# A change to a kernel

A Trainium2 kernel in raw Bass. Each change is traced through the code before it is run; then its result is given, and at the end why.

## The inputs

From the reference program:

~~~python
D_MODEL = 2048
BATCH = 1
SEQ = 512
DEPTH = 1
DEC_BATCH = 8
DEC_SEQ = 4
PAST_LEN = 4096
PAGE_SIZE = 128
MIX_A = D_MODEL // 2
MIX_B = D_MODEL - MIX_A
GDN_HEADS = 8
GDN_DK = MIX_A // GDN_HEADS
GDN_DV = MIX_A // GDN_HEADS
QK_W = GDN_HEADS * GDN_DK
QKV_W = 2 * QK_W + GDN_HEADS * GDN_DV
CONV_W = 4
CHUNK = 64
POOL_WINDOWS = (2, 4, 8, 16)
POOL_GROUPS = len(POOL_WINDOWS)
POOL_CH = MIX_B // POOL_GROUPS
POOL_BUF = max(POOL_WINDOWS) - 1
N_MEM = 256
X_HEADS = 4
X_HEAD_DIM = D_MODEL // X_HEADS
EPS = 1e-6
COL_ZA = QKV_W
COL_A = COL_ZA + GDN_HEADS * GDN_DV
COL_B = COL_A + GDN_HEADS
COL_U = COL_B + GDN_HEADS
COL_ZB = COL_U + MIX_B
IN_COLS = COL_ZB + MIX_B
kernel_name = "hymba_gdn_pool_memxattn_step"
_drawn_inputs = setup_inputs
def setup_inputs(seed: int = 0) -> dict:
    key = jax.random.key(seed)
    ks = jax.random.split(key, 26)
    f32 = jnp.float32
    n_l = DEPTH
    def nrm(k, shape, scale):
        return jax.random.normal(k, shape, f32) * scale
    def gain(k, shape):
        return 1.0 + 0.02 * jax.random.normal(k, shape, f32)
    dt = jnp.exp(jax.random.uniform(ks[11], (n_l, GDN_HEADS), f32, math.log(1e-3), math.log(1e-1)))
    dt_bias = dt + jnp.log(-jnp.expm1(-dt))
    a_log = jnp.log(jax.random.uniform(ks[12], (n_l, GDN_HEADS), f32, 1.0, 16.0))
    return {
        "x_prompt": nrm(ks[0], (BATCH, SEQ, D_MODEL), 1.0),
        "x_sample": nrm(ks[1], (DEC_BATCH, DEC_SEQ, D_MODEL), 1.0),
        "mem_prompt": nrm(ks[2], (BATCH, N_MEM, D_MODEL), 1.0),
        "cache_mem_k": nrm(ks[3], (n_l, DEC_BATCH, N_MEM, X_HEADS, X_HEAD_DIM), 1.0),
        "cache_mem_v": nrm(ks[4], (n_l, DEC_BATCH, N_MEM, X_HEADS, X_HEAD_DIM), 1.0),
        "state_delta": nrm(ks[5], (n_l, DEC_BATCH, GDN_HEADS, GDN_DK, GDN_DV), 0.1),
        "state_conv": nrm(ks[6], (n_l, DEC_BATCH, CONV_W - 1, QKV_W), 1.0),
        "state_pool": nrm(ks[7], (n_l, DEC_BATCH, POOL_BUF, MIX_B), 1.0),
        "norm_mix": gain(ks[8], (n_l, D_MODEL)),
        "w_in": nrm(ks[9], (n_l, D_MODEL, IN_COLS), D_MODEL ** -0.5),
        "conv_w": nrm(ks[10], (n_l, CONV_W, QKV_W), CONV_W ** -0.5),
        "a_log": a_log,
        "dt_bias": dt_bias,
        "gdn_norm": gain(ks[13], (n_l, GDN_DV)),
        "pool_w": nrm(ks[14], (n_l, POOL_GROUPS, POOL_CH, POOL_CH), POOL_CH ** -0.5),
        "pool_scale": gain(ks[15], (n_l, MIX_B)),
        "w_out": nrm(ks[16], (n_l, D_MODEL, D_MODEL), D_MODEL ** -0.5),
        "norm_mem": gain(ks[17], (n_l, D_MODEL)),
        "norm_cross": gain(ks[18], (n_l, D_MODEL)),
        "w_cq": nrm(ks[19], (n_l, D_MODEL, D_MODEL), D_MODEL ** -0.5),
        "w_ck": nrm(ks[20], (n_l, D_MODEL, D_MODEL), D_MODEL ** -0.5),
        "w_cv": nrm(ks[21], (n_l, D_MODEL, D_MODEL), D_MODEL ** -0.5),
        "w_co": nrm(ks[22], (n_l, D_MODEL, D_MODEL), D_MODEL ** -0.5),
        "norm_final": gain(ks[23], (D_MODEL,)),
    }
def setup_inputs(seed=0):
    import zlib
    import numpy as np
    out = dict(_drawn_inputs(seed))
    spreads = {}
    factors = {'gdn_norm': 7.543,
     'pool_scale': 8.0,
     'norm_mem': 2.824,
     'norm_cross': 8.0,
     'norm_final': 2.868}
    for name, (base, spread) in spreads.items():
        noise = np.random.default_rng([zlib.crc32(name.encode()), seed]).standard_normal(out[name].shape)
        drawn = base * np.exp(spread * noise) if base else spread * noise
        out[name] = jnp.asarray(drawn.astype(out[name].dtype))
    for name, factor in factors.items():
        out[name] = (out[name] * factor).astype(out[name].dtype)
    return out
~~~

## The kernel

This version passes the check below. Parts that the changes do not touch are left out, as marked.

~~~python
from contextlib import ExitStack
from dataclasses import dataclass
import numpy as np
import concourse.bass as bass
from concourse import mybir
F32 = mybir.dt.float32
F32R = mybir.dt.float32r
ALU = mybir.AluOpType
ACT = mybir.ActivationFunctionType
AX_X = mybir.AxisListType.X
P = 128
D = 2048
KT = D // P
SEQ = 512
NB, NT = 8, 4
NS = NB * NT
TOK = SEQ + NS
# ... lines 18 to 20 left out
XH, XD = 4, 512
# ... lines 22 to 48 left out
T32 = 32
# ... lines 50 to 88 left out
        self.sem, self.left_at = sem, left_at
# ... lines 90 to 93 left out
        self.wait, self.run = wait, run
def build(nc, t):
    with ExitStack() as ctx:
        ARENA, ARENA_END = 16512, 229344
        def sem(name):
            return ctx.enter_context(nc.semaphore(name))
        def put(name, shape, dtype, at):
            return nc.alloc_sbuf_tensor_at(name, [P] + list(shape), dtype, offset=ARENA + 4 * at)
        def area(start, end):
            pos = [start]
            def take(name, shape, dtype=F32):
                n = int(np.prod(shape))
                o = put(name, shape, dtype, pos[0])
                pos[0] += -(-n // 8) * 8
                assert pos[0] <= end, (name, pos[0], end)
                return o
# ... lines 110 to 112 left out
        M_HIGH = M_RAW + 4 * D
        M_A = M_HIGH + 2 * D
        M_B = M_A + 2 * KT * TOK
        M_C = M_B + KT * TOK
        M_END = (ARENA_END - ARENA) // 32 * 8
        raw = [put(f"w_raw{i}", [KT, P], F32, M_RAW + i * D) for i in range(4)]
        low = [put(f"w_low{i}", [KT, P], F32R, M_RAW + i * D) for i in range(4)]
        high = [put(f"w_high{i}", [KT, P], F32R, M_HIGH + i * D) for i in range(2)]
# ... lines 121 to 123 left out
        a_hi = put("a_hi", [KT, TOK], F32R, M_A)
        a_lo = put("a_lo", [KT, TOK], F32R, M_A + KT * TOK)
# ... lines 126 to 132 left out
        M_HIMIX = M_END - KT * TOK
# ... lines 134 to 140 left out
        xT_d = nc.dram_tensor("xT_scratch", [KT, P, TOK], F32, kind="Internal").ap()
        x2_d = nc.dram_tensor("x2_scratch", [CH, P, D], F32, kind="Internal").ap()
        x2s_d = nc.dram_tensor("x2s_scratch", [NS, KT, 4, NS], F32, kind="Internal").ap()
        kvT_d = nc.dram_tensor("kvT_scratch", [2 * KT, P, MEM], F32, kind="Internal").ap()
        keysT_d = nc.dram_tensor("keysT_scratch", [NB, P, KT, MEM], F32, kind="Internal").ap()
# ... lines 146 to 156 left out
        pj_read = sem("pj_read")
# ... lines 158 to 162 left out
        def source(stage, j, q, v=False):
            if stage == "mem":
                return (w_cv if v else w_ck)[:, KW * q:KW * q + KW, bass.ds((j - 4 if v else j) * 512, 512)]
            if stage == "head":
                return w_in[:, :, bass.ds(j * P + q * MIX, P)]
            if stage == "pool":
                return w_in[:, :, bass.ds(j * 256 + (COL_ZB if q < 2 else COL_U) + (q % 2) * P, P)]
            if stage == "co":
                return w_co[:, KW * j:KW * j + KW, q * 512:(q + 1) * 512]
            return {"out": w_out, "cq": w_cq}[stage][:, :, bass.ds(j * 512 + q * P, P)]
        def load_ahead(sp, stage, j, q, v=False):
# ... lines 174 to 205 left out
        def multiply(pe, stage, j, q, xh, xl, n_tok=TOK, steps=None):
# ... lines 207 to 209 left out
            at_least(pe, pj_read, 4 * FIRST["head"] - 4 if is_first(j) and stage == "head" and q == 0 else w - 1)
            parts = [(0, HALF), (HALF, HALF)] if n_tok == TOK else [(0, n_tok)]
            for k in range(KT):
                for m, (wt, x) in enumerate(((high[q % 2], xh), (high[q % 2], xl), (low[q], xh))):
                    for b, (o, n) in enumerate(parts):
                        if m == 2 and b == len(parts) - 1:
                            for step in steps.get(k, ()):
                                if isinstance(step, Tiles):
                                    step.wait(pe)
                        mm = pe.matmul(pj[:, 2 * (q % 2) + b, 0:n], wt[:, k, :], x(k, o, n),
                                       start=(k == 0 and m == 0), stop=(k == KT - 1 and m == 2))
                if k == KT - 1:
                    mm.then_inc(tile_done, 1)
                for step in steps.get(k, ()):
# ... lines 224 to 226 left out
        def product(q, n_tok=TOK):
            return pj[:, 2 * (q % 2):2 * (q % 2) + 2, 0:HALF] if n_tok == TOK else pj[:, 2 * (q % 2), 0:n_tok]
        def halves(x):
            return x.rearrange("p (b n) -> p b n", b=2)
        hm_hi = put("hm_hi", [KT, MEM], F32R, M_B)
        hm_lo = put("hm_lo", [KT, MEM], F32R, M_B + KT * MEM)
        vrow = put("vrow", [3, P], F32, M_A)
        scrow = put("scrow", [QKV], F32, M_W)
        sct = put("sct", [3, HEADS, NB, 3], F32, M_END - 3 * HEADS * NB * 3)
        take = area(M_W, M_END - 576)
        xin = [take(f"xin{i}", [D]) for i in range(2)]
        xst = take("xst", [D])
        xsm = put("xsm", [D], F32, M_A + KT * TOK)
        xts = take("xts", [KT, P])
        kts = take("kts", [4, MEM])
        diag, rbc = take("diag", [P]), take("rbc", [P])
        xs_cols = put("xs_cols", [KT, P], F32, M_W + 2 * D)
# ... lines 244 to 289 left out
        def x_take_high(act, c, slot, part, dst, lo, rows, g0):
            act.wait_ge(x_turned, c + 1)
            for m in range(4):
                k = 4 * part + m
                a = act.activation(dst[:, k, bass.ds(lo, rows)], dk[:, slot % 3, m * rows:(m + 1) * rows], ACT.Copy,
                                   scale=gain[:, g0 + k:g0 + k + 1])
            a.then_inc(x_high, 1)
        def x_take_low(dve, nhigh, slot, part, hi, dst, lo, rows, g0):
            dve.wait_ge(x_high, nhigh + 1)
            for m in range(4):
                k = 4 * part + m
                a = dve.scalar_tensor_tensor(dst[:, k, bass.ds(lo, rows)], dk[:, slot % 3, m * rows:(m + 1) * rows],
                                             gain[:, g0 + k:g0 + k + 1], hi[:, k, bass.ds(lo, rows)].bitcast(F32),
# ... lines 303 to 334 left out
        def sp_mem(sp):
# ... lines 336 to 343 left out
            for j in range(MEM_GROUPS):
                for q in range(4):
# ... lines 346 to 354 left out
                    if q == 2 and 1 <= j <= 5:
# ... lines 356 to 363 left out
                        sp.dma_start(xT_d[:, :, j * P - P:j * P - P + x_block(j)].rearrange("k p r -> p k r"),
# ... lines 365 to 370 left out
        def store_natural(sp, g):
            dst = (t["mem_k_prompt"] if g < KEY_GROUPS else t["mem_v_prompt"])[0, 0].rearrange("(m p) h d -> p m (h d)", p=P)
            sp.wait_ge(pj_read, 4 * g + 4)
            sp.dma_start(dst[:, :, bass.ds((g % KEY_GROUPS) * 512, 512)], mst[:]).then_inc(mst_stored, 16)
# ... lines 375 to 377 left out
        def turn_natural(g, i):
            def step(pe):
                pe.wait_ge(pj_read, 4 * g + 4)
# ... lines 381 to 391 left out
        def multiply_mem(pe, j, q, steps):
            w = 4 * j + q
            pe.wait_ge(hi_cast, w + 1)
            if q == 0:
                at_least(pe, pj_read, 4 * j - 4)
            u = 0
            for wt, xs in ((high_wide[q % 2], (hm_hi, hm_lo)), (low_wide[q], (hm_hi,))):
                if len(xs) == 1:
                    pe.wait_ge(lo_split, w + 1)
                for k in range(KW):
                    for x in xs:
# ... lines 403 to 407 left out
                        for step in steps.get(u, ()):
                            step(pe)
                        u += 1
        def multiply_first(pe, third, fourth, fifth):
            pe.wait_ge(hi_cast, 1)
            for m in range(2):
                pe.wait_ge(x_bank, (1, 3)[m])
                for k in range(KW):
                    for x in (hm_hi, hm_lo):
                        pe.matmul(pj[:, m, :], x[:, k, m * P:(m + 1) * P], high_wide[0][:, k, :], start=(k == 0 and x is hm_hi), stop=False)
# ... lines 418 to 425 left out
        def pe_mem(pe):
            pe.wait_ge(const_loaded, 16)
            pe.wait_ge(mem_gain_loaded, 16)
            pe.transpose(dk[:, 3, 0:KT], vrow[0:KT, 2, :], ident[0:KT, 0:KT]).then_inc(vec_turned, 1)
# ... lines 430 to 484 left out
        def take_natural(eng, g, m):
# ... lines 486 to 493 left out
            a.then_inc(pj_read, 2)
        def act_mem(act):
            act.preload_act_table_set("sqrt_and_others")
            act.dma_start(vrow[0:KT, 2, :], t["norm_mem"].rearrange("o (k p) -> (o k) p", p=P)).then_inc(mem_gain_loaded, 16)
# ... lines 498 to 533 left out
        def dve_mem(dve):
            dve.wait_ge(vec_turned, 1)
            dve.tensor_copy(gain[:, G_MEM:G_MEM + KT], dk[:, 3, 0:KT]).then_inc(vec_ready, 1)
            dve.wait_ge(vec_ready, 1)
            def vectors(dve):
                dve.wait_ge(vec_turned, 2)
                dve.tensor_copy(gain[:, 0:G_MEM], dk[:, 3, 0:G_MEM])
                dve.tensor_copy(gain[:, G_MEM + KT:NGAIN], dk[:, 3, G_MEM + KT:NGAIN])
# ... lines 542 to 597 left out
        take = area(M_DELTA, M_ROWS)
# ... lines 599 to 629 left out
        take = area(M_B + 10 * TOK, M_B + 16 * TOK)
# ... lines 631 to 639 left out
        mixo = put("mixo", [KT, TOK], F32, M_B)
# ... lines 641 to 683 left out
        take = area(M_W + 4096, M_W + 8192)
        ab_raw = take("ab_raw", [KT, 16])
        ab_f = take("ab_f", [KT, 64])
        ab = take("ab", [KT, P], F32R)
        AB_HIGH, AB_LOW = slice(0, 64), slice(64, P)
        take = area(M_B, M_B + 10 * TOK)
# ... lines 690 to 696 left out
        def sp_rows(sp, q):
            if q is None:
# ... lines 699 to 717 left out
        def pe_rows(pe):
            pe.wait_ge(ab_low, 1)
            pe.wait_ge(vec_ready, 3)
            for k in range(KT):
                for m, x in enumerate((a_hi, a_lo)):
                    for b in range(2):
                        mm = pe.matmul(dk[:, b, 0:HALF], ab[:, k, :], x[:, k, b * HALF:(b + 1) * HALF],
                                       start=(k == 0 and m == 0), stop=(k == KT - 1 and m == 1))
# ... lines 726 to 750 left out
        def dve_rows(dve, q):
# ... lines 752 to 758 left out
            if q == "halves":
                dve.wait_ge(ab_done, 1)
                step(dve.tensor_copy(halves(r_w[0:64, :]), dk[AB_LOW, 0:2, 0:HALF]))
                step(dve.tensor_tensor(halves(r_h[0:64, :]), dk[AB_HIGH, 0:2, 0:HALF], halves(r_w[0:64, :]), ALU.add))
            if q == 1:
                x, e, w, l, g, u = (r[H_, :] for r in (r_x, r_e, r_w, r_l, r_g, r_h))
                dve.wait_ge(rowa, 6)
                step(dve.tensor_scalar(w, e, 1.0, None, ALU.add))
                step(dve.tensor_scalar(g, w, 1.0, None, ALU.is_equal))
                step(dve.scalar_tensor_tensor(u, w, -1.0, g, ALU.add, ALU.add))
                step(dve.reciprocal(u, u))
                dve.wait_ge(rowa, 7)
                step(dve.tensor_tensor(l, l, g, ALU.add))
                step(dve.tensor_tensor(l, l, u, ALU.mult))
                step(dve.tensor_tensor(l, l, e, ALU.mult))
                step(dve.scalar_tensor_tensor(l, x, 0.0, l, ALU.max, ALU.add))
                step(dve.tensor_scalar(g, l, head_col[H_, 3:4], None, ALU.mult))
            if q == "sums":
                src, dst = r_g[H_, :], r_h[H_, :]
                for s in (1, 2, 4, 8, 16, 32, 64, 128):
                    if s < 128:
                        a, b = (r[:, 0:SEQ].rearrange("p (c n) -> p c n", c=CH) for r in (src, dst))
                        dve.tensor_copy(b[:, :, 0:s], a[:, :, 0:s])
                        dve.tensor_tensor(b[:, :, s:P], a[:, :, s:P], a[:, :, 0:P - s], ALU.add)
# ... lines 783 to 787 left out
                    if s < NT:
                        last = dve.tensor_tensor(b[:, :, s:NT], a[:, :, s:NT], a[:, :, 0:NT - s], ALU.add)
# ... lines 790 to 816 left out
        def pool_ext(pool, h, q):
# ... lines 818 to 823 left out
            pool.tensor_copy(ext_sample(ext)[:, :, 0:3], sct[:, q, bass.ds(h, 1), :, :]).then_inc(ext_state, 1)
        def pool_last(pool, h, q):
            pool.wait_ge(pj_read, 4 * (8 + h) + q + 1)
# ... lines 827 to 829 left out
        def act_take(act, h, q):
            act.wait_ge(tile_done, 4 * (8 + h) + q + 1)
            if q == 3:
                at_least(act, vz_silu, h)
                act.activation(halves(zraw[:]), product(q), ACT.Copy).then_inc(pj_read, 1)
# ... lines 835 to 839 left out
            act.activation(ext_sample(ext)[:, :, 3:CSEG],
                           pj[:, b + 1, SEQ - HALF:HALF].rearrange("p (b t) -> p b t", b=NB), ACT.Copy).then_inc(pj_read, 1)
# ... lines 842 to 852 left out
        def sp_st(sp, h, q):
            sp.wait_ge(st_ready, 3 * h + q + 1)
            c = bass.ds((h + 1) * P + (q * MIX - P), P)
            sp.dma_start(t["conv_prompt"][0, 0, :, c], st[0:3, q, 0, :]).then_inc(st_stored, 16)
            sp.dma_start(t["conv_sample"].rearrange("o b j n -> (o b j) n")[:, c], st[0:24, q, 1, :]).then_inc(st_stored, 16)
        def dve_conv(dve, h, q):
            if q == 0:
                at_least(dve, conv_done, 3 * h)
                dve.tensor_copy(hw[:], convw[:, :, :, bass.ds(h, 1)].rearrange("p j g o -> p j (g o)")).then_inc(hw_ready, 1)
                dve.wait_ge(hw_ready, h + 1)
            dve.wait_ge(pj_read, 4 * (8 + h) + q + 1)
# ... lines 864 to 866 left out
            for j in range(1, 4):
                dve.wait_ge(conv_step, 9 * h + 3 * q + j)
                a = dve.scalar_tensor_tensor(y, ext[:, j:j + YN], hw[:, j, q:q + 1], y, ALU.mult, ALU.add)
                a.then_inc(conv_step if j < 3 else conv_done, 1)
        def act_delta(act, n, q, cast, rows, late_take=lambda: None):
# ... lines 872 to 878 left out
            if q == 0:
# ... lines 880 to 888 left out
                act.wait_ge(pj_read, 4 * (8 + n) + 4)
# ... lines 890 to 941 left out
            if q == 3:
# ... lines 943 to 949 left out
                act.activation(halves(rno), dk[:, 0:2, 0:HALF], ACT.Ln, scale=1.0 / P, bias=eps_col).then_inc(oln_done, 1)
# ... lines 951 to 957 left out
        def substitute(eng, n):
            for j in range(BLK - 1):
# ... lines 960 to 963 left out
                eng.tensor_tensor(xs[:, :, j + 1:BLK], xs[:, :, j + 1:BLK], xt[:, :, j + 1:BLK], ALU.add).then_inc(sub_step, 1)
        def start_columns(eng):
            eng.tensor_copy(xs[:], cst[:, C_E16:C_E16 + BLK].unsqueeze(1).to_broadcast([P, CH + 1, BLK])).then_inc(sub_step, 1)
        def dve_delta(dve, n, q, split, conv):
            if q == 0:
                if is_first(n):
# ... lines 970 to 980 left out
                dve.tensor_copy(hc[:, :, 0:4], cols[:, :, 0:4, bass.ds(n, 1)].rearrange("p q b o -> p q (b o)"))
                dve.tensor_copy(hc[S_, :, 4:5], cols[S_, :, 4, bass.ds(n, 1)]).then_inc(hc_ready, 1)
# ... lines 983 to 993 left out
            if q == 1:
# ... lines 995 to 1003 left out
                dve.tensor_reduce(comp[:, 0:CH, :], fold[:].rearrange("p c (a i) -> p c i a", i=BLK), AX_X, ALU.add)
                dve.tensor_reduce(comp[S_, CH, :], us[S_, :].rearrange("p (a i) -> p i a", i=BLK), AX_X, ALU.add).then_inc(comp_ready, 1)
# ... lines 1006 to 1027 left out
            if q == 2:
                dve.wait_ge(tu_done, NLEV * n + 1)
                dve.tensor_tensor(u32[:], u32[:], dk[:, 1, 0:CH * T32].rearrange("p (c n) -> p c n", c=CH), ALU.add).then_inc(u_next, 1)
# ... lines 1031 to 1034 left out
            if q == 3:
                for c in range(CH):
                    if c > 0:
                        dve.wait_ge(ks_done, 3 * n + c)
                        dve.scalar_tensor_tensor(rr[:], dk[:, 0, 0:P], hc[:, 3, c:c + 1], vb[:, c, :], ALU.mult,
                                                 ALU.add).then_inc(r_ready, 1)
# ... lines 1041 to 1056 left out
                    else:
                        dve.scalar_tensor_tensor(sst[:, c % 2, :], sst[:, (c + 1) % 2, :], gcb[:, c * P + P - 1:c * P + P],
                                                 dk[:, 2, 0:P], ALU.mult, ALU.add).then_inc(s_ready, 1)
                dve.wait_ge(os_done, n + 1)
                dve.tensor_tensor(os_, qs_, dk[:, 2, P:P + NS], ALU.add).then_inc(os_ready, 1)
                dve.wait_ge(sup_done, n + 1)
                dve.wait_ge(s0_scaled, n + 1)
                dve.tensor_tensor(s0[:].rearrange("p (r b) n -> p r (b n)", r=2), s0[:].rearrange("p (r b) n -> p r (b n)", r=2),
                                  dk[:, 0:2, :], ALU.add).then_inc(s0_new, 1)
# ... lines 1066 to 1072 left out
                o = mixo[:, bass.ds(n, 1), :].rearrange("p o n -> p (o n)")
# ... lines 1074 to 1128 left out
        def pe_delta(n):
            chunk = lambda x, c: x[:, c * P:(c + 1) * P]
            def norms(pe):
                if is_first(n):
# ... lines 1133 to 1137 left out
                for i in range(4):
                    for part in (sq_high, sq_low):
                        mm = pe.matmul(dk[:, i, 0:HALF], ones_r[:], part[:, i // 2, (i % 2) * HALF:(i % 2 + 1) * HALF],
                                       start=part is sq_high, stop=part is sq_low)
# ... lines 1142 to 1277 left out
            def o_norm(pe):
                pe.wait_ge(sq_split.sem, sq_split.at(4 * n + 4))
                pe.wait_ge(s0_new, n + 1)
                for b in range(2):
                    for part in (sqo_high, sqo_low):
                        mm = pe.matmul(dk[:, b, 0:HALF], ones_r[:], part[:, b * HALF:(b + 1) * HALF],
                                       start=part is sqo_high, stop=part is sqo_low)
# ... lines 1285 to 1300 left out
        def sp_delta(sp, n, q):
            if q == 0:
# ... lines 1303 to 1305 left out
                for i, o in enumerate((gcb, betab)):
                    sp.dma_start(o[:], row_d[i, bass.ds(n, 1), :].to_broadcast([P, TOK])).then_inc(row_loaded, 16)
                at_least(sp, s0_stored, 16 * n)
                sp.dma_start(s0[:], t["state_delta"][0, :, bass.ds(n, 1), :, :].rearrange("b o k v -> k (b o) v")).then_inc(s0_loaded, 16)
        def sp_delta_out(sp, n):
            sp.wait_ge(s_ready, 4 * n + 4)
            sp.dma_start(t["delta_prompt"][0, 0, bass.ds(n, 1), :, :].rearrange("o k v -> k (o v)"), sst[:, 1, :]).then_inc(s_stored, 16)
            sp.wait_ge(s0_new, n + 1)
            sp.dma_start(t["delta_sample"][0, :, bass.ds(n, 1), :, :].rearrange("b o k v -> k (b o) v"), s0[:]).then_inc(s0_stored, 16)
# ... lines 1315 to 1321 left out
        def is_first(h):
            return isinstance(h, int) and h == 0
        def sp_heads(sp):
            def body(h):
                for q in range(4):
                    load_ahead(sp, "head", h, q)
                    if is_first(h):
# ... lines 1329 to 1339 left out
                    if q == 3 and not is_first(h):
                        sp_delta_out(sp, h - 1)
            loop_heads(sp, body, True)
        def act_heads(act):
            def body(h):
                for q in range(4):
# ... lines 1346 to 1350 left out
                    if is_first(h):
# ... lines 1352 to 1363 left out
                    if q != 3 and (is_first(h) or q != 1):
# ... lines 1365 to 1369 left out
        def dve_heads(dve):
            def body(h):
                for q in range(4):
# ... lines 1373 to 1377 left out
                    if is_first(h):
                        if q == 1:
                            dve_rows(dve, "halves")
# ... lines 1381 to 1393 left out
        def pool_heads(pool):
            pool_rows(pool)
            def body(h):
                for q in range(4):
# ... lines 1398 to 1400 left out
                    if is_first(h):
                        last()
                    if is_first(h) and q == 3:
# ... lines 1404 to 1411 left out
                    if is_first(h):
# ... lines 1413 to 1416 left out
        def pe_heads(pe):
            def body(h):
                steps = delta_steps(h - 1) if not is_first(h) else [
# ... lines 1420 to 1426 left out
        take = area(M_W, M_DELTA)
# ... lines 1428 to 1431 left out
        take = area(M_DELTA, M_HIMIX)
        pw = take("pw", [2, 2, P])
        take = area(M_ROWS, M_END)
# ... lines 1435 to 1437 left out
        mix_hi = put("mix_hi", [KT, TOK], F32R, M_HIMIX)
        mix_lo = put("mix_lo", [KT, TOK], F32R, M_B)
# ... lines 1440 to 1446 left out
        take = area(M_DELTA + 2 * 2 * P, M_HIMIX + 6 * TOK)
# ... lines 1448 to 1487 left out
        def sp_pool(sp):
            def body(g):
                first = is_first(g)
                for q in range(4):
# ... lines 1492 to 1494 left out
                    if q == 0:
# ... lines 1496 to 1499 left out
                        sp.dma_start(spool[0:NB * BUF, :], t["state_pool"].rearrange("o b j n -> (o b j) n")[:, bass.ds(g * 256, 256)]).then_inc(spool_loaded, 16)
# ... lines 1501 to 1521 left out
        def act_pool(act):
            def body(g):
                first = is_first(g)
                for q in range(4):
# ... lines 1526 to 1551 left out
                    if q < 2:
                        act.activation(halves(mixo[:, 8 + 2 * g + q, :]), product(q), ACT.Silu).then_inc(pj_read, 1)
# ... lines 1554 to 1562 left out
                    act.activation(u_sample(ux)[:, :, 0:BUF],
                                   pj[:, b, HALF:HALF + NB * BUF].rearrange("p (b j) -> p b j", b=NB), ACT.Copy).then_inc(pj_read, 1)
# ... lines 1565 to 1589 left out
        def dve_windows(dve, g, i):
            n = 2 * g + i
            dve.wait_ge(pj_read, 4 * (16 + g) + 2 + i + 1)
            src = ux[:]
            for m in range(g + 1):
                dst = (us_a, us_b)[m % 2][:]
                lo = (2 << m) - 1
                dve.tensor_tensor(dst[:, lo:UN], src[:, lo:UN], src[:, lo - (1 << m):UN - (1 << m)], ALU.add).then_inc(win_step, 1)
# ... lines 1598 to 1612 left out
        def dve_map(dve, g):
            dve.wait_ge(pooled, g + 1)
            for d in range(2):
                o = halves(mixo[:, 8 + 2 * g + d, :])
# ... lines 1617 to 1652 left out
        def pool_ucol(pool, g, i):
            pool.wait_ge(pj_read, 4 * (16 + g) + 2 + i + 1)
# ... lines 1655 to 1675 left out
        def pe_pool(pe):
            def body(g):
                first = is_first(g)
# ... lines 1679 to 1683 left out
                for q in range(4):
# ... lines 1685 to 1689 left out
                    if q >= 2:
                        pe.wait_ge(spool_loaded, 16 * g + 16)
                        pe.wait_ge(pj_read, w - 1)
                        pe.transpose(pj[:, 2 * (q % 2), HALF:HALF + NB * BUF], spool[0:NB * BUF, (q - 2) * P:(q - 1) * P],
                                     ident[0:NB * BUF, 0:NB * BUF]).then_inc(spool_turned, 1)
                    multiply(pe, "pool", g, q, tokens(a_hi), tokens(a_lo), TOK, steps[q])
            body(0)
# ... lines 1697 to 1707 stand in the diff
        x2_turned, xs_turned, x2s_stored = (sem(n) for n in ("x2_turned", "xs_turned", "x2s_stored"))
        xs_t = [put(f"xs_t{i}", [4, NS], F32, M_W - 272 + i * 4 * NS) for i in range(2)]
        assert take.pos[0] + 1536 <= M_HIMIX
        kin_late = put("kin_late", [BLOCKS, P], F32, take.pos[0])
        kout_late = [put("kout_late0", [2, BLOCKS, T32], F32, take.pos[0] + BLOCKS * P),
# ... lines 1713 to 1723 left out
                b, h = divmod(2 * POOL_UNITS + i - 1, XH)
                keys_in(sp, kin_late, b, h * XD, k_late_loaded, quarters)
        def dve_keys_late(dve, i):
            if 1 < i <= OUT_UNITS + 1:
                dve.wait_ge(k_late_loaded.sem, k_late_loaded.at(64 * (i - 1)))
# ... lines 1729 to 1738 stand in the diff
                    load_ahead(sp, "out", j, q)
                    if is_first(j) and q == 0:
# ... lines 1741 to 1747 stand in the diff
            body(0)
            body(1)
            body(2)
            body(3)
        def sp_x2(sp, i):
# ... lines 1753 to 1759 stand in the diff
                for a in range(4):
                    sp.dma_start(x2s_d[:, i - 3:i + 1, a, :], xs_t[i // 4 % 2][a * NS:(a + 1) * NS]).then_inc(x2s_stored, 16)
        def act_out(act):
            def body(j):
                for q in range(4):
                    cast_high(act, "out", j, q + 1)
                    if is_first(j) and q == 0:
# ... lines 1767 to 1771 left out
                    act.wait_ge(pj_read, 80 + i + 1)
                    act.activation(a_hi[:, bass.ds(i, 1), :].rearrange("p o n -> p (o n)"), x2[q % 2][:], ACT.Copy,
                                   scale=gain[:, bass.ds(G_CROSS + i, 1)]).then_inc(h_high, 1)
                    at_least(act, acc_done, i)
                    act.activation(sqx[:], x2[q % 2][:], ACT.Square).then_inc(sqx_ready, 1)
# ... lines 1777 to 1779 left out
        def dve_out(dve):
            def body(j):
                for q in range(4):
                    if is_first(j) and q == 0:
                        dve_windows(dve, NG - 1, 1)
                    split_low(dve, "out", j, q + 1)
                    if is_first(j) and q == 0:
                        dve_map(dve, NG - 1)
                        mix_take_low(dve, 4)
# ... lines 1789 to 1800 stand in the diff
                                             ALU.mult, ALU.subtract).then_inc(h_low, 1)
                    if q == 0:
# ... lines 1803 to 1809 stand in the diff
            pool.wait_ge(pooled, NG)
            pool.memset(acc[:], 0.0).then_inc(acc_zero, 1)
            pool.wait_ge(acc_zero, 1)
            def body(i):
                pool.wait_ge(sqx_ready, i + 1)
                at_least(pool, acc_done, i)
                pool.tensor_tensor(acc[:], acc[:], sqx[:], ALU.add).then_inc(acc_done, 1)
# ... lines 1817 to 1834 left out
        qx = put("qx", [KT, TOK], F32, M_B)
# ... lines 1836 to 1839 left out
        KH = KT // 4
# ... lines 1841 to 1918 left out
        def t_make(dve, S, idx):
# ... lines 1920 to 1924 left out
            if idx == 4:
                dve.wait_ge(sums_done, 1)
                for k in range(2):
                    dve.wait_ge(x2_stored[k], 512)
# ... lines 1929 to 1934 left out
            dve.tensor_tensor(q_both[:], a_hi[:, i::2 * KH, :].bitcast(F32), a_lo[:, i::2 * KH, :].bitcast(F32), ALU.add).then_inc(
# ... lines 1936 to 1954 left out
        def part_sums(dve, S, G):
# ... lines 1956 to 1959 left out
            for n, (o, a, b, op) in enumerate(((5, 3, 4, ALU.add), (3, 0, 3, ALU.subtract), (1, 5, 0, ALU.subtract),
# ... lines 1961 to 1971 left out
        def combine(dve, S, G, o):
# ... lines 1973 to 1975 left out
            if o == 1:
                dve.wait_ge(S.first_out.sem, S.first_out.at(G // 2 + 1))
                dve.tensor_tensor(c12, q_bank(o), c11, ALU.add).then_inc(S.rest_out.sem, 1)
            if o == 2:
                dve.wait_ge(S.rest_out.sem, S.rest_out.at(base + 1))
                dve.tensor_tensor(c11, q_bank(o), c11, ALU.add).then_inc(S.rest_out.sem, 1)
            if o == 3:
                dve.wait_ge(S.rest_out.sem, S.rest_out.at(base + 1))
                dve.tensor_tensor(c22, q_bank(o), c12, ALU.add).then_inc(S.rest_out.sem, 1)
# ... lines 1985 to 1987 left out
            if o == 5:
                dve.wait_ge(S.rest_out.sem, S.rest_out.at(base + 3))
                dve.tensor_tensor(c12, q_bank(o), c12, ALU.add).then_inc(S.rest_out.sem, 1)
                dve.wait_ge(S.rest_out.sem, S.rest_out.at(base + 4))
                dve.tensor_tensor(c22, q_bank(o), c22, ALU.add).then_inc(S.rest_out.sem, 1)
            if o == 6:
                dve.wait_ge(S.rest_out.sem, S.rest_out.at(base + 5))
                dve.tensor_tensor(c12, q_bank(o), c12, ALU.add).then_inc(S.rest_out.sem, 1)
        def seven(pe, S, G, o):
            n, p, kh = 7 * G + o, G // 2, G % 2
            pe.wait_ge(S.part_split.sem, S.part_split.at(n + 1))
            if G == 0:
                if o < 4:
                    pe.wait_ge(pj_read, S.base + (3 if o < 2 else 4))
# ... lines 2002 to 2023 left out
        def sp_cq(sp):
# ... lines 2025 to 2031 left out
            for i in range(2):
                sp.wait_ge(x2_stored[i], 512)
# ... lines 2034 to 2040 left out
            load_keys(sp, 0, 0)
            sp_ktb(sp, 1)
            load_keys(sp, 0, 1, 0, 2)
        def act_cq(act):
            for q in range(4):
# ... lines 2046 to 2057 left out
                act.activation(halves(qx[:, q, :]), product(q), ACT.Copy).then_inc(pj_read, 1)
# ... lines 2059 to 2069 left out
        def dve_cq(dve):
# ... lines 2071 to 2101 left out
            dve.wait_ge(pj_read, 100)
# ... lines 2103 to 2117 left out
        take = area(M_C + C_ONE, M_W)
        svr = take("svr", [XD])
        qs = take("qs", [KT, NS])
# ... lines 2121 to 2123 left out
        take = area(M_RAW, M_RAW + 3584)
# ... lines 2125 to 2127 left out
        take = area(M_W + 12288, M_END - 64 - NB * NS)
# ... lines 2129 to 2132 left out
        M_PT, M_VT = M_A, M_A + 4 * D
# ... lines 2134 to 2138 left out
        qm = [put(f"qm{g}", [2, DT, NS], F32, M_A + 8 * D + 2 * g * DT * NS) for g in range(4)]
# ... lines 2140 to 2144 left out
        key_place = {name: put(f"keys_{name}", [4, DT, MEM], F32, at) for name, at in PLACES.items()}
        value_place = {name: put(f"values_{name}", [4, 2, XD], F32, at) for name, at in PLACES.items()}
# ... lines 2147 to 2155 left out
        def load_keys(sp, h, r, first=0, end=4):
            sp.dma_start(key_place[keys_at(h, r)][:, first:end], keysT_d[2 * first + r:2 * end:2, :, DT * h:DT * h + DT, :].rearrange(
                "b p d m -> p b d m")).then_inc(rows_loaded[keys_at(h, r)], 16)
# ... lines 2159 to 2191 left out
        TILES = 4 * XH
        AGAIN = 3 * XH
        every_product = rest_out.at(7 * PAIRS)
        def load_product(sp, w):
            c, h = divmod(w % TILES, XH)
            if w >= 4 + TILES:
                sp.wait_ge(samples_done.sem, samples_done.at(w - TILES + 1))
            elif w >= 4:
                sp.wait_ge(tile_done, TILE + w - 3)
            sp.dma_start(raw_co[h][:], source("co", h, c)).then_inc(w_loaded[h], 16)
        def cast_product(act, w):
            act.wait_ge(w_loaded[w % 4], 16 * (FIRST["co"] + w // 4) + 16)
            if w > 1:
                act.wait_ge(tile_done, TILE + w - 1)
            act.activation(high_wide[w % 2][:], raw_co[w % 4][:], ACT.Copy).then_inc(hi_cast, 1)
        def split_product(dve, w):
            if w >= AGAIN:
                dve.wait_ge(samples_done.sem, samples_done.at(w - AGAIN + 1))
            dve.wait_ge(hi_cast, TILE + w + 1)
            dve.tensor_tensor(low_co[w % 4][:], raw_co[w % 4][:], high_wide[w % 2][:].bitcast(F32), ALU.subtract).then_inc(lo_split, 1)
        def load_turned_values(sp, h):
            sp.dma_start(vt_raw[h][:], kvT_d[KT + DT * h:KT + DT * h + DT].rearrange("k p m -> p k m")).then_inc(vt_loaded[h].sem, 16)
        def load_half_rows(sp, i):
            sp.dma_start(y_half[i][:], x2_d[:, :, i * 1024:(i + 1) * 1024].rearrange("n p c -> p n c")).then_inc(x_half_loaded[i].sem, 16)
        def sp_attention(sp):
            sp.wait_ge(part_done.sem, part_done.at(7 * GROUPS))
            load_keys(sp, 0, 1, 2, 4)
# ... lines 2219 to 2224 left out
            load_product(sp, 0)
# ... lines 2226 to 2228 left out
            load_product(sp, 1)
            load_turned_values(sp, 2)
            sp.wait_ge(qs_scaled, 1)
            sp.wait_ge(sc_done.sem, sc_done.at(XH))
            load_product(sp, 2)
# ... lines 2234 to 2242 stand in the diff
            at_least(dve, sk_done, 2 * h)
            for g in range(4):
                a = dve.tensor_tensor(qm[g][:], qs[:, DT * h:DT * h + DT, :].unsqueeze(1).to_broadcast([P, 2, DT, NS]),
                                      own[:, 2 * g:2 * g + 2, :].unsqueeze(2).to_broadcast([P, 2, DT, NS]), ALU.mult)
            a.then_inc(qm_ready.sem, 1)
        def probabilities(dve, h):
# ... lines 2249 to 2352 left out
        def act_attention(act):
# ... lines 2354 to 2362 left out
            cast_product(act, 0)
# ... lines 2364 to 2367 left out
            cast_product(act, 1)
# ... lines 2369 to 2378 left out
        def dve_attention(dve):
# ... lines 2380 to 2392 left out
            dve.tensor_tensor(qs[:], qx[:, :, SEQ:TOK], rsb[:].unsqueeze(1).to_broadcast([P, KT, NS]), ALU.mult).then_inc(qs_scaled, 1)
# ... lines 2394 to 2409 left out
            split_product(dve, 0)
# ... lines 2411 to 2414 left out
        s_rows = put("s_rows", [D], F32, M_S0 + D)
        gain_rows = put("gain_rows", [D], F32, M_S0)
        sq_junk = put("sq_junk", [512], F32, M_B + 8192)
        gain_loaded, xs_loaded = Reused(old_rows, 16), Reused(mst_stored, 128)
        x_half_loaded = [Reused(x2_stored[i], 512) for i in range(2)]
        (out_done, row_added, row_squared, row_summed, row_root, row_over, row_gained, row_scaled_a, row_scaled_v, s_added) = (
# ... lines 2421 to 2426 stand in the diff
        ROW_ORDER = {nc_: i for i, nc_ in enumerate(ROW_UNITS[u] for u in sorted(ROW_UNITS))}
        UNITS = 32
        def request_step(u):
            h, step = divmod(u + 5, 6)
            return (h, step) if 1 <= h < XH else (None, None)
        def bank_of(n):
# ... lines 2433 to 2439 left out
        def sp_products(sp):
            sp.wait_ge(p_turned.sem, p_turned.at(XH))
            load_half_rows(sp, 0)
            for u in range(24):
                h, step = request_step(u)
                if u in TILE_UNITS and u >= XH:
                    load_product(sp, TILE_UNITS[u] + 4)
# ... lines 2447 to 2449 left out
                if step in (3, 4):
                    sp.wait_ge(sv_done.sem, sv_done.at(2 * h + step - 2))
                    if h + 1 < XH:
                        load_keys(sp, h + 1, step - 3)
                    elif step == 3:
                        sp.dma_start(gain_rows[:], t["norm_final"].rearrange("(o n) -> o n", o=1).to_broadcast([P, D])).then_inc(gain_loaded.sem, 16)
# ... lines 2456 to 2471 stand in the diff
                    act_request_exps(act, h)
                if step == 2:
                    act_requests(act, h)
                if step == 4:
                    act_values(act, h)
                if step == 5:
                    act_context(act, h)
                if w is not None:
# ... lines 2480 to 2501 left out
        def dve_products(dve):
            for u in range(UNITS):
                h, step = request_step(u - 1)
                w = TILE_UNITS.get(u)
                if step == 1:
                    request_maximum(dve, h)
                if step == 2:
# ... lines 2509 to 2516 stand in the diff
                        queries(dve, h + 1)
                if w is not None:
                    if w == 0:
                        dve_turned(dve, 3)
                    dve_product(dve, w, 0)
                    dve_product(dve, w, 1)
                else:
                    dve_rows_unit(dve, u)
        def pe_products(pe):
# ... lines 2526 to 2552 left out
            def samples(w):
                c, h = divmod(w % TILES, XH)
# ... lines 2555 to 2557 left out
                if w == TILES + XH:
                    pe.wait_ge(s_added.sem, s_added.at(4))
                if w == TILES + 2 * XH:
# ... lines 2561 to 2583 left out
            for u in range(UNITS):
                h, step = request_step(u)
                if u in TILE_UNITS:
                    w = TILE_UNITS[u]
# ... lines 2588 to 2593 left out
                    if AGAIN <= w + 1 < TILES:
# ... lines 2595 to 2608 left out
                if 23 <= u < 29:
                    samples(TILES + 2 * (u - 23))
                    samples(TILES + 2 * (u - 23) + 1)
# ... lines 2612 to 2622 left out
        def dve_rows_unit(dve, u):
            def add(n, c):
# ... lines 2625 to 2627 left out
                dve.tensor_tensor(y_chunk(n, c), dk[:, i % 3, :], y_chunk(n, c), ALU.add).then_inc(row_added.sem, 1)
            def add_samples(c):
# ... lines 2630 to 2632 left out
                for g in range(4):
                    if g:
                        dve.wait_ge(s_added.sem, s_added.at(base + g))
                    dve.tensor_tensor(chunk_at(4, c), sample_bank(c)[g * NS:(g + 1) * NS, :], chunk_at(4, c), ALU.add).then_inc(s_added.sem, 1)
# ... lines 2637 to 2640 left out
            def root(n):
# ... lines 2642 to 2644 left out
                dve.tensor_reduce(ssq[rows, n, 4:5], ssq[rows, n, 0:4], AX_X, ALU.add).then_inc(row_summed.sem, 1)
# ... lines 2646 to 2660 left out
            add(n, c)
# ... lines 2662 to 2704 left out
        def sp_rows_out(sp):
# ... lines 2706 to 2726 left out
            for s, v in ((mst_stored, 128), (kts_stored, 128), (xts_stored, 80), (st_stored, 768), (s_stored, 128),
                         (s0_stored, 128), (ust_stored, 16 * 72), (old_rows, 16), (x2_stored[0], 512), (x2_stored[1], 512),
# ... lines 2729 to 2797 left out
~~~

## The check

Each version is built for the chip and then run in the instruction-level simulator with its race detector on. The run must end, and the outputs must be finite and agree with the reference within bounds. A version can fail by a data race, a semaphore race, a deadlock, NaN or inf, wrong values, a read of memory that it has not written, or a refusal by the build. The simulator fills memory that was never written with NaN and refuses most reads of bytes that still belong to an earlier tile. The race detector takes semaphore waits and drains, with what follows from them, as order. Queue order serves between TensorE's matmuls and transposes, except in the row-tile case below; on another engine it does not order a compute instruction's write after an earlier compute instruction's read, whatever the distance. It also counts as data races, when nothing orders them, two engines on one PSUM bank and 32-partition quadrant, reads included; two matmuls from different row tiles of one tiling mode into one bank and quadrant; and two Pool instructions in which different Q7 cores both read or both write the same 16 partitions, the cores being counted from each operand's start partition. A wait on an engine's compute instruction covers its earlier compute instructions. Most reads of SBUF or PSUM bytes last written under another tensor's name are refused, padding included.

## Change 1, to the kernel above

~~~diff
--- before.py
+++ after.py
@@ -1697,11 +1697,11 @@
             with pe.Fori(1, NG) as g:
                 body(g)
         take = area(M_W, M_HIMIX)
-        xr = [take(f"xr{i}", [TOK]) for i in range(2)]
+        xr = [take(f"xr{i}", [TOK]) for i in range(2)] + [put("xr2", [TOK], F32, M_A + (2 * KT - 1) * TOK)]
         x2 = [take(f"x2_{i}", [TOK]) for i in range(2)]
         sqx = take("sqx", [TOK])
         acc = take("acc", [TOK])
-        xr_loaded = [sem(f"xr_loaded{i}") for i in range(2)]
+        xr_loaded = [sem(f"xr_loaded{i}") for i in range(3)]
         x2_stored = [sem(f"x2_stored{i}") for i in range(2)]
         (h_high, h_low, sqx_ready, acc_zero, acc_done) = (sem(n) for n in (
             "h_high", "h_low", "sqx_ready", "acc_zero", "acc_done"))
@@ -1729,10 +1729,10 @@
                 for f in range(2):
                     at_least(dve, k_late_stored[f], 64 * (i - 2))
                     keys_turn(dve, kout_late[f], kin_late[:, :, f * 2 * T32:(f + 1) * 2 * T32]).then_inc(k_late_turned.sem, 1)
-        def sp_residual(sp, j, q):
-            if 4 * j + q >= 2:
-                sp.wait_ge(x2_stored[q % 2], 64 * (2 * j + q // 2))
-            sp.dma_start(xr[q % 2][:], xT_d[bass.ds(4 * j + q, 1), :, :].rearrange("k p n -> p (k n)")).then_inc(xr_loaded[q % 2], 16)
+        def sp_residual(sp, i):
+            if i >= 3:
+                sp.wait_ge(x2_stored[(i - 3) % 2], 64 * ((i - 3) // 2 + 1))
+            sp.dma_start(xr[i % 3][:], xT_d[i:i + 1, :, :].rearrange("k p n -> p (k n)")).then_inc(xr_loaded[i % 3], 16)
         def sp_out(sp):
             def body(j):
                 for q in range(4):
@@ -1741,7 +1741,10 @@
                         sp_ust(sp, NG - 1, 1)
                         sp.wait_ge(d_tile, 8)
                         sp.wait_ge(ux_turned, 8)
-                    sp_residual(sp, j, q)
+                    if is_first(j) and q == 0:
+                        sp_residual(sp, 0)
+                    if 4 * j + q + 1 < KT:
+                        sp_residual(sp, 4 * j + q + 1)
                     if q or not is_first(j):
                         sp_x2(sp, 4 * j + q - 1)
                     load_late_units(sp, 4 * j + q, SP_QUARTERS)
@@ -1753,7 +1756,7 @@
             sp.wait_ge(x2_turned, i + 1)
             rows = x2_d[:, :, i * P:(i + 1) * P].rearrange("n (q t) (a f) -> a t (n q) f", t=T32, f=T32)
             for a in range(4):
-                sp.dma_start(rows[a], xr[i % 2][a * T32:(a + 1) * T32, 0:SEQ].rearrange("t (b f) -> t b f", f=T32)).then_inc(
+                sp.dma_start(rows[a], xr[i % 3][a * T32:(a + 1) * T32, 0:SEQ].rearrange("t (b f) -> t b f", f=T32)).then_inc(
                     x2_stored[i % 2], 16)
             if i % 4 == 3:
                 sp.wait_ge(xs_turned, i + 1)
@@ -1789,12 +1792,14 @@
                     i = 4 * j + q
                     dve_keys_late(dve, i)
                     dve.wait_ge(tile_done, 80 + i + 1)
-                    dve.wait_ge(xr_loaded[q % 2], 32 * j + 16 * (q // 2) + 16)
+                    dve.wait_ge(xr_loaded[i % 3], 16 * (i // 3) + 16)
                     at_least(dve, x2_turned, i - 1)
                     at_least(dve, sqx_ready, i - 1)
                     at_least(dve, h_low, i - 1)
-                    dve.tensor_tensor(halves(x2[q % 2][:]), product(q), halves(xr[q % 2][:]), ALU.add).then_inc(pj_read, 1)
+                    dve.tensor_tensor(halves(x2[q % 2][:]), product(q), halves(xr[i % 3][:]), ALU.add).then_inc(pj_read, 1)
                     dve.wait_ge(h_high, i + 1)
+                    if i == KT - 1:
+                        dve.wait_ge(x2_stored[0], 512)
                     dve.scalar_tensor_tensor(a_lo[:, bass.ds(i, 1), :].rearrange("p o n -> p (o n)"), x2[q % 2][:],
                                              gain[:, bass.ds(G_CROSS + i, 1)],
                                              a_hi[:, bass.ds(i, 1), :].rearrange("p o n -> p (o n)").bitcast(F32),
@@ -1803,7 +1808,7 @@
                         at_least(dve, x2s_stored, 64 * (j - 1))
                     dve.transpose(xs_t[j % 2][:, q, :], x2[q % 2][:, SEQ:TOK]).then_inc(xs_turned, 1)
                     dve.wait_ge(pj_read, 80 + i + 1)
-                    dve.transpose(xr[q % 2][:, 0:SEQ], x2[q % 2][:, 0:SEQ]).then_inc(x2_turned, 1)
+                    dve.transpose(xr[i % 3][:, 0:SEQ], x2[q % 2][:, 0:SEQ]).then_inc(x2_turned, 1)
             for j in range(4):
                 body(j)
         def pool_sum(pool):
@@ -2234,9 +2239,9 @@
             load_turned_values(sp, 3)
             sp.wait_ge(p_turned.sem, p_turned.at(XH - 1))
             load_product(sp, 3)
-            load_keys(sp, 1, 1)
             sp.wait_ge(sv_done.sem, sv_done.at(2))
             load_keys(sp, 1, 0)
+            load_keys(sp, 1, 1)
         def sp_ktb(sp, h):
             sp.dma_start(ktb[h % 2][:], kvT_d[DT * h:DT * h + DT].rearrange("k p m -> p k m")).then_inc(ktb_loaded[h % 2].sem, 16)
         def queries(dve, h):
@@ -2421,6 +2426,8 @@
             Reused(s, HEADS) for s in (ssq_done, db_ready, t0_done, t_ready, own_ready, rep_done, t_next, tt_done, sup_done, os_done))
         y_stored = sem("y_stored")
         TILE_UNITS = {u: w for w, u in enumerate((0, 1, 2, 3, 8, 9, 10, 11, 16, 17, 18, 19, 20, 21, 22, 23))}
+        CAST_UNITS = {u: w + 1 for u, w in TILE_UNITS.items() if w + 1 < TILES and u + 1 in TILE_UNITS}
+        CAST_UNITS.update({u - 1: w for u, w in TILE_UNITS.items() if u and u - 1 not in TILE_UNITS})
         ROW_UNITS = {u: nc_ for u, nc_ in enumerate(((0, 0), (1, 0), (2, 0), (3, 0)), 4)}
         ROW_UNITS.update({u: nc_ for u, nc_ in enumerate(((0, 1), (1, 1), (2, 1), (3, 1)), 12)})
         ROW_UNITS.update({24 + 2 * n + i: (n, 2 + i) for n in range(CH) for i in range(2)})
@@ -2456,16 +2463,16 @@
                         sp.dma_start(s_rows[S_, :], x2s_d.rearrange("t k a i -> t (k a i)")).then_inc(xs_loaded.sem, 16)
                     else:
                         load_half_rows(sp, 1)
-                if 3 <= u < 7:
-                    load_product(sp, u + 1)
+                if 2 <= u < 6:
+                    load_product(sp, u + 2)
             for w in range(TILES + 4, TILES + AGAIN):
                 load_product(sp, w)
         def act_products(act):
             for u in range(UNITS):
                 h, step = request_step(u - 1)
                 w = TILE_UNITS.get(u)
-                if w is not None and 1 < w + 1 < TILES:
-                    cast_product(act, w + 1)
+                if CAST_UNITS.get(u, 0) > 1:
+                    cast_product(act, CAST_UNITS[u])
                 if 0 < u < XH - 1:
                     act_turned_values(act, u + 1)
                 if step == 1:
@@ -2509,8 +2516,8 @@
                     probabilities(dve, h)
                 if 0 < u < XH - 1:
                     dve_turned_values(dve, u + 1)
-                if w is not None and w + 1 < TILES:
-                    split_product(dve, w + 1)
+                if u in CAST_UNITS:
+                    split_product(dve, CAST_UNITS[u])
                 if step == 1:
                     request_sums(dve, h)
                     if h + 1 < XH:
~~~

### Trace

1. Hunks in order, no judgement.
 - `xr` gains a third buffer `xr2`, 544 words at `M_A + (2 * KT - 1) * TOK`. `xr_loaded` becomes three semaphores.
 - `sp_residual` takes one index i: slot i % 3, waiting on `x2_stored` of store i - 3.
 - `sp_out` issues residual 0 in step 0, and residual i + 1 in every step i below 15.
 - `sp_x2` stores from `xr[i % 3]`.
 - `dve_out` waits, reads and transposes with i % 3. At i = 15 a wait `x2_stored[0]` >= 512 is added before the `a_lo` write.
 - `sp_attention` moves `load_keys(sp, 1, 1)` behind `sv_done` 2 and `load_keys(sp, 1, 0)`.
 - `CAST_UNITS` is new. `sp_products` loads tiles 4 to 7 one unit earlier. `act_products` and `dve_products` take their tile from `CAST_UNITS`.

2. Place of `xr2`. `a_lo` starts at `M_A + KT * TOK` and has 16 rows of 544, so `xr2` is exactly its row 15 and ends at `M_A + 2 * KT * TOK` = `M_B`. It touches neither `a_hi` nor `mix_lo` (at `M_B`). It costs no arena space, and the assert on `take.pos[0]` is unaffected because it uses `put`.

3. Does the first load of `xr2` hit a live `a_lo`? The pool products read `tokens(a_lo)`, row 15 included. Residual 2 is issued in SP step 1. In step 0 SP has passed `sp.wait_ge(d_tile, 8)`. `dve_windows` runs for groups 0 to 3 with two halves each, so 8 is the last group's second windows call. That call, `dve_windows(NG-1, 1)`, waits `pj_read` 4*19+4 = 80. That evacuation follows the last pool tile, and a wait on a PE matmul covers its earlier matmuls. The pool matmuls are therefore ordered before the load. The out products read `mix_hi` and `mix_lo`. Closed.

4. End of `xr2`'s use against the real row 15. Its turns are i = 2, 5, 8, 11, 14. At i = 14 DVE waits `xr_loaded[2]` >= 16*4+16 = 80, reads the slot, waits `pj_read` 95, and transposes into it. SP's `sp_x2(14)` waits `x2_turned` 15 and posts 4 * 16 on `x2_stored[0]`. Even stores 0 to 14 are eight, so 8 * 64 = 512. The added wait before the i = 15 `a_lo` write requires exactly that total. The write covers all 544 columns under the name `a_lo`, so cq later reads bytes written under that name.

5. Can that wait close a cycle? `sp_x2(14)` stands in SP step 15 behind `load_ahead(out, 3, 3)`, whose body is left out. In DVE step 15, `split_low`, the `pj_read` increment and the keys all precede the new wait, so a weight slot freed by tile 15 or earlier does not need `h_low` 16. Residual 16 is skipped by `< KT`. `x2_turned` 15 is from the previous DVE step. No cycle is visible.

6. Counts in the middle. Step 2: residual 3 waits `x2_stored[0]` >= 64*(0+1), from store 0, issued in SP step 1. Step 3: residual 4 waits `x2_stored[1]` >= 64, from store 1, issued in step 2. Step 14: residual 15 waits `x2_stored[0]` >= 64*7 = 448, from store 12, issued in step 13. Each wait follows its own issue. DVE's i = 3 waits `xr_loaded[0]` >= 32 and i = 15 waits 96; loads 0, 3, 6, 9, 12, 15 give 96.

7. Do stores mix on one semaphore? Store 2 is issued in step 3, after step 2 waited for store 0. Store 14 is issued after 448 was waited. Store 13 is no longer waited before store 15, since no residual 16 exists. Is there a wait they could both meet? The remaining waits for the stores on `x2_stored[1]` are for 512, the full total of all eight, so no subset can meet it. The Trainium skill's DMA page warns about two transfers in flight on one semaphore with an intermediate threshold; none remains here. The two read different buffers: 13 % 3 = 1 and 15 % 3 = 0.

8. Transposes into xr. DVE i = 15 writes `xr[0]`, whose store 12 was waited by SP before load 15, and DVE waits on load 15. The tail SEQ:TOK is only read by the add, covered by the `pj_read` wait; the next load follows the store, which follows `x2_turned`. Closed.

9. Residual 1 is now issued in step 0, ahead of `load_ahead(out, 0, 1)`. Could `xr1`, in the old pool area at `M_W`, still be read? The takes at 1428 to 1431 are left out. The waits ahead of it are `d_tile` 8 (windows done) and `ux_turned` 8 (ux transposes), the same that guard residual 0 in the neighbouring words. The windows' own accesses are covered, since the last windows call increments `d_tile` to 8. The `ust` store just issued by `sp_ust` is not waited in the printed lines, but a weight load's slot wait would not have awaited it either. Nothing printed shows a conflict; a small uncertainty remains.

10. Indices: `body(0)` to `body(3)` use Python integers, so `xr[i % 3]`, `xT_d[i:i + 1]` and the `if` are legal. One more hardware semaphore is needed. The total is not formable, and `Reused` suggests thrift; 256 exist by the skill's architecture page.

11. Attention keys. Does anything before `sv_done` 2 need keys (1,1)? Keys (1,0) were already loaded only after that wait, and head 1 takes its requests in `pe_products` from u = 1, `request_step(1)` = (1, 0). The places come from `keys_at`, unchanged, and later loading of (1,1) only lengthens the time its place was free. The order within PE is left out, but r = 0 then 1 is the order used by `sp_products` steps 3 and 4. Closed.

12. `CAST_UNITS` by hand. `TILE_UNITS` maps 0-3 to 0-3, 8-11 to 4-7, 16-23 to 8-15. First part: 0:1, 1:2, 2:3, 8:5, 9:6, 10:7, 16:9 up to 22:15. Unit 3 and 11 drop out, since 4 and 12 are not tile units. The update adds 7:4 and 15:8. Every tile 1 to 15 occurs once, in ascending order. ACT skips unit 0 by `> 1`, as tile 1 is cast in `act_attention`; DVE splits tile 1 at unit 0, as before.

13. Does delaying casts 4 and 8 starve PE? PE needs tile 4 at unit 8. ACT's unit 7 begins with the cast, waiting `w_loaded[0]` and `tile_done` TILE+3, both from earlier units. DVE's unit 7 has request step 5 and splits before `dve_rows_unit`; the rows before it are from PE units 4 to 6. At unit 15, `request_step(14)` = (3, 1): DVE takes `request_maximum` of PE unit 14, then split 8; ACT casts first. SP's unit 8 load of tile 8 waits tile 4, which needs only SP units up to 7. No cycle.

14. Earlier loads: u = 2 loads tile 4 after `tile_done` TILE+1 (tile 0 finished, hence its cast and split too); u = 5 loads tile 7 after TILE+4, tile 3 of PE unit 3. In between, SP waits `sv_done` 3 and 4 in units 4 and 5, from PE units 4 and 5 at latest, and no load 4 to 7 is needed before unit 7. Slots and `w_loaded` counts keep their order.

15. Weighing: the riskiest new access is `xr2` inside `a_lo` row 15. It is closed at the start by `sp.wait_ge(d_tile, 8)` and at the end by `dve.wait_ge(x2_stored[0], 512)`. Residual doubt lies in the early `xr1` load and left-out lines. The forecast is a pass.

Verdict before the run: it passes the check (chance of passing: 83 in 100).

### Result

The version passed the check. It also gave the right result on a Trainium2 chip.

## Why change 1 passed

A near version failed with a semaphore race:

~~~text
SemaphoreRace: SP (I-802) increments semaphore 230:xr_loaded0 from 16 to 32 and is not ordered after DVE (I-4471)'s wait for it >= 16, which can be met by SP (I-798) (incremented it to 16) and also by this update: on hardware the wait may pass after either.
~~~

From that version to this one:

~~~diff
--- before.py
+++ after.py
@@ -1702,5 +1702,5 @@
         sqx = take("sqx", [TOK])
         acc = take("acc", [TOK])
-        xr_loaded = [sem(f"xr_loaded{i}") for i in range(2)]
+        xr_loaded = [sem(f"xr_loaded{i}") for i in range(3)]
         x2_stored = [sem(f"x2_stored{i}") for i in range(2)]
         (h_high, h_low, sqx_ready, acc_zero, acc_done) = (sem(n) for n in (
@@ -1733,5 +1733,5 @@
             if i >= 3:
                 sp.wait_ge(x2_stored[(i - 3) % 2], 64 * ((i - 3) // 2 + 1))
-            sp.dma_start(xr[i % 3][:], xT_d[i:i + 1, :, :].rearrange("k p n -> p (k n)")).then_inc(xr_loaded[i % 2], 16)
+            sp.dma_start(xr[i % 3][:], xT_d[i:i + 1, :, :].rearrange("k p n -> p (k n)")).then_inc(xr_loaded[i % 3], 16)
         def sp_out(sp):
             def body(j):
@@ -1793,5 +1793,5 @@
                     dve_keys_late(dve, i)
                     dve.wait_ge(tile_done, 80 + i + 1)
-                    dve.wait_ge(xr_loaded[q % 2], 32 * j + 16 * (q // 2) + 16)
+                    dve.wait_ge(xr_loaded[i % 3], 16 * (i // 3) + 16)
                     at_least(dve, x2_turned, i - 1)
                     at_least(dve, sqx_ready, i - 1)
~~~

The easiest place to break is the pairing of residual loads with their semaphores, now that three loads can be outstanding. `sp_residual` holds load i only for store i - 3, so nothing makes load 2 wait until DVE has passed its wait for load 0. In this version load i increments `xr_loaded[i % 3]`, and DVE waits `xr_loaded[i % 3]` for `16 * (i // 3) + 16`. The next increment of the same semaphore is load i + 3, which waits in `x2_stored` for store i. Store i follows `x2_turned` i + 1, which DVE posts after its wait for load i. Each threshold can then be met by one load only.

The near version kept two semaphores: load i incremented `xr_loaded[i % 2]`. Loads 0 and 2 both went to `xr_loaded0`, and load 2 has no wait because `i >= 3` is false. That is the increment from 16 to 32 in the message, ordered neither after DVE's wait for 16 nor after load 0's increment, which that wait counts. The rule comes from the message; the skill's DMA page gives the same hazard, since increments of two transfers in flight can together fill the count.

The new buffer over `a_lo` row 15 is held by `sp.wait_ge(d_tile, 8)` before and `dve.wait_ge(x2_stored[0], 512)` after.

The trace in hindsight. The forecast was right. Steps 3 and 4 closed the borrowed row, and step 6 counted loads and waits correctly (residual 3 at 64, `xr_loaded[0]` at 96). Step 6 did not ask which other load could meet each wait; step 7 asked that for `x2_stored` only, so the near version's fault was not examined.

Step 7 is right in "Store 13 is no longer waited before store 15": the old load 15 waited `x2_stored[1]` for 64 * 7 = 448, which is the seven odd stores 1 to 13, and the new load 15 waits on `x2_stored[0]`. In the new code the last intermediate wait on `x2_stored[1]` is load 14's, for 384.

Step 9 rested on left-out lines; the pass settles its doubt for the simulator, and steps 10 and 11's doubts too.

To carry over. When a DMA ring grows from two buffers to three, check that the next increment of each of its completion semaphores is ordered after the consumer's previous wait on it or after the increments which that wait counted.
